# A change to a kernel

A Trainium2 kernel in raw Bass. Each change is traced through the code before it is run; then its result is given, and at the end why.

## The inputs

From the reference program:

~~~python
D_MODEL = 1024
BATCH = 1
SEQ = 512
DEPTH = 2
CHUNK = 64
N_A_LAYERS = DEPTH // 2
N_B_LAYERS = DEPTH - N_A_LAYERS
EPS = 1e-6
SGU_BLOCK = 128
SGU_WIDTH = 2 * D_MODEL
SGU_GROUPS = 8
SGU_GROUP_DIM = SGU_WIDTH // SGU_GROUPS
N_HEADS = 16
HEAD_DIM = D_MODEL // N_HEADS
Q_BLOCK = 128
N_GROUPS = 4
EXPERTS_PER_GROUP = 8
N_EXPERTS = N_GROUPS * EXPERTS_PER_GROUP
TOP_K = 2
D_EXPERT = D_MODEL // 2
EXPERT_BLOCK = 128
kernel_name = "yoco_gmlp_fox_hmoe_trunk"
_drawn_inputs = setup_inputs
def setup_inputs(seed: int = 0) -> dict:
    key = jax.random.key(seed)
    ks = jax.random.split(key, 32)
    def nrm(k, shape, scale):
        return jax.random.normal(k, shape, jnp.float32) * scale
    def gain(k, shape):
        return 1.0 + 0.02 * jax.random.normal(k, shape, jnp.float32)
    NA, NB, L = N_A_LAYERS, N_B_LAYERS, DEPTH
    return {
        "x": nrm(ks[0], (BATCH, SEQ, D_MODEL), 1.0),
        "a_norm": gain(ks[1], (NA, D_MODEL)),
        "a_w_in": nrm(ks[2], (NA, D_MODEL, 2 * SGU_WIDTH), D_MODEL ** -0.5),
        "a_b_in": nrm(ks[3], (NA, 2 * SGU_WIDTH), 0.01),
        "a_v_norm": gain(ks[4], (NA, SGU_WIDTH)),
        "a_w_s": nrm(ks[5], (NA, SGU_GROUPS, SGU_BLOCK, SGU_BLOCK), SGU_BLOCK ** -0.5),
        "a_b_s": gain(ks[6], (NA, SGU_GROUPS, SGU_BLOCK)),
        "a_w_out": nrm(ks[7], (NA, SGU_WIDTH, D_MODEL), SGU_WIDTH ** -0.5),
        "kv_norm": gain(ks[8], (D_MODEL,)),
        "kv_w": nrm(ks[9], (D_MODEL, 2 * D_MODEL + N_HEADS), D_MODEL ** -0.5),
        "kv_b_f": nrm(ks[10], (N_HEADS,), 0.01),
        "k_norm": gain(ks[11], (HEAD_DIM,)),
        "b_norm": gain(ks[12], (NB, D_MODEL)),
        "b_w_qg": nrm(ks[13], (NB, D_MODEL, 2 * D_MODEL), D_MODEL ** -0.5),
        "q_norm": gain(ks[14], (NB, HEAD_DIM)),
        "b_w_out": nrm(ks[15], (NB, D_MODEL, D_MODEL), D_MODEL ** -0.5),
        "m_norm": gain(ks[16], (L, D_MODEL)),
        "m_w_group": nrm(ks[17], (L, D_MODEL, N_GROUPS), D_MODEL ** -0.5),
        "m_b_group": nrm(ks[18], (L, N_GROUPS), 0.01),
        "m_w_expert": nrm(ks[19], (L, D_MODEL, N_EXPERTS), D_MODEL ** -0.5),
        "m_b_expert": nrm(ks[20], (L, N_EXPERTS), 0.01),
        "m_w1": nrm(ks[21], (L, N_EXPERTS, D_MODEL, D_EXPERT), D_MODEL ** -0.5),
        "m_w3": nrm(ks[22], (L, N_EXPERTS, D_MODEL, D_EXPERT), D_MODEL ** -0.5),
        "m_w2": nrm(ks[23], (L, N_EXPERTS, D_EXPERT, D_MODEL), D_EXPERT ** -0.5),
    }
def setup_inputs(seed=0):
    import zlib
    import numpy as np
    out = dict(_drawn_inputs(seed))
    spreads = {}
    factors = {'a_b_in': 2.969,
     'kv_norm': 3.213,
     'kv_b_f': 8.0,
     'k_norm': 8.0,
     'b_norm': 4.08,
     'q_norm': 5.244,
     'm_b_group': 3.181,
     'm_b_expert': 3.165}
    for name, (base, spread) in spreads.items():
        noise = np.random.default_rng([zlib.crc32(name.encode()), seed]).standard_normal(out[name].shape)
        drawn = base * np.exp(spread * noise) if base else spread * noise
        out[name] = __import__('jax').numpy.asarray(drawn.astype(out[name].dtype))
    for name, factor in factors.items():
        out[name] = (out[name] * factor).astype(out[name].dtype)
    return out
~~~

## The kernel

This version passes the check below. Parts that the changes do not touch are left out, as marked.

~~~python
from contextlib import ExitStack
import concourse.bass as bass
from concourse import mybir
F32 = mybir.dt.float32
I32 = mybir.dt.int32
BF16 = mybir.dt.bfloat16
F32R = mybir.dt.float32r
ALU = mybir.AluOpType
ACT = mybir.ActivationFunctionType
AX = mybir.AxisListType.X
P = 128
D = 1024
T = 512
NT = T // P
KD = D // P
EPS = 1e-6
# ... lines 17 to 19 left out
HEADS = 16
PAIRS = HEADS // 2
DH = D // HEADS
NG = 4
EPG = 8
NE = NG * EPG
# ... lines 26 to 28 left out
CAP = 32
CG = P // CAP
CW = D // CG
EXTRA = T // CAP - 1
SLOTS = 2 * T
MAX_ITEMS = SLOTS // CAP + NE
N_BASE = MAX_ITEMS + 4
NBUF = 3
COL = 512
# ... lines 38 to 41 left out
def trunk(nc, x_in, a_norm, a_w_in, a_b_in, a_v_norm, a_w_s, a_b_s, a_w_out, kv_norm, kv_w, kv_b_f, k_norm,
          b_norm, b_w_qg, q_norm, b_w_out, m_norm, m_w_group, m_b_group, m_w_expert, m_b_expert,
          m_w1, m_w3, m_w2, out):
    with ExitStack() as ctx:
        def sb(name, shape, dt=F32):
            return ctx.enter_context(nc.sbuf_tensor(name, shape, dt))
        def sem(name):
            return ctx.enter_context(nc.semaphore(name))
# ... lines 50 to 56 left out
        X = sb("X", [P, NT, D])
# ... lines 58 to 60 left out
        gain = sb("gain", [P, D])
        h_tok = H[:, :].rearrange("p (t g k r) -> p t g k r", t=NT, g=CG, k=KD)
        hT = H[:, :].rearrange("p (k n) -> p k n", k=KD)
        TILE = KD * COL
# ... lines 65 to 68 left out
        ring = [EB[1][:, s * TILE:(s + 1) * TILE].rearrange("p (k n) -> p k n", k=KD) for s in range(2)]
        ring_lo = [EB_r[1][:, s * TILE:(s + 1) * TILE].rearrange("p (k n) -> p k n", k=KD) for s in range(2)]
        ring_hi = [EB_r[0][:, s * TILE:(s + 1) * TILE].rearrange("p (k n) -> p k n", k=KD) for s in range(2)]
# ... lines 72 to 83 left out
        V = EB[2][:, 2 * TILE:3 * TILE].rearrange("p (t n) -> p t n", t=NT)
# ... lines 85 to 90 left out
        hrow = [scr(s * D, (s + 1) * D).rearrange("p (k q) -> p k q", k=KD) for s in range(2)]
# ... lines 92 to 102 left out
        xT = scr(CW, 2 * CW).rearrange("p (k c) -> p k c", k=KD)
# ... lines 104 to 107 left out
        S = scr(6 * CW - P, 6 * CW).rearrange("p (c j) -> p c j", c=NT)
        slot_w = scr(6 * CW, 6 * CW + MAX_ITEMS)
# ... lines 110 to 113 left out
        y_parts = SCR_r[:, Y0:Y0 + 4 * CW].rearrange("p (i k n) -> p i k n", i=2, k=2)
# ... lines 115 to 125 left out
        both = route(2 * NT * NE).rearrange("p (k t n) -> p k t n", k=2, t=NT)
# ... lines 127 to 142 left out
        pos_i = sb("pos_i", [P, 8], I32)
        slot_p = sb("slot_p", [P, 1])
        item_slot = sb("item_slot", [P, N_BASE])
        n0_i = sb("n0_i", [1, NE + 2], I32)
        ss = sb("ss", [P, NT])
        rms = sb("rms", [P, NT])
        rinv = sb("rinv", [P, NT])
        vss = sb("vss", [P, NT, 4])
        hss = sb("hss", [P, 2, 8])
        hr = sb("hr", [P, 2, 8])
        nmx = sb("nmx", [P, 3, 2])
        rsum = sb("rsum", [P, 3, 2])
        rrec = sb("rrec", [P, 3, 2])
        eps = sb("eps", [P, 1])
        cols_raw = sb("cols_raw", [N_COLS, P])
        cols = sb("cols", [P, N_COLS])
# ... lines 159 to 164 stand in the diff
        wr = sb("wr", [P, KD, NR])
        br = sb("br", [P, NR])
        ident = sb("ident", [P, P])
        tri = sb("tri", [P, P])
        tri_cap = sb("tri_cap", [NE, NE])
        tri_in = sb("tri_in", [P, P])
        ones = sb("ones", [P, P])
        ident_b = sb("ident_b", [P, P], BF16)
        mask_b = sb("mask_b", [P, P], BF16)
        iota_m = sb("iota_m", [P, NE])
        iota_c = sb("iota_c", [P, CAP])
        thr = sb("thr", [P, EXTRA + 1])
        ps_four = [ctx.enter_context(nc.psum_tensor(f"ps{i}", [P, 4 * COL], F32)) for i in range(2)]
        ps = [ps_four[i // 4][:, i % 4 * COL:(i % 4 + 1) * COL] for i in range(8)]
# ... lines 179 to 186 left out
        w_hi = sem("w_hi")
        w_lo = sem("w_lo")
        h_lo = sem("h_lo")
        acc_ready = sem("acc_ready")
        dve_step = sem("dve_step")
        act_step = sem("act_step")
        norm = {}
        for n in ("a", "kv", "b"):
# ... lines 195 to 200 stand in the diff
        a_diag = sem("a_diag")
        a_bc_done = sem("a_bc_done")
        u_scaled = sem("u_scaled")
        router_scaled = sem("router_scaled")
        router_ht_v = sem("router_ht_v")
# ... lines 206 to 219 left out
        x_moe = sem("x_moe")
# ... lines 221 to 227 left out
        end_moved = sem("end_moved")
# ... lines 229 to 231 left out
        for l in range(2):
# ... lines 233 to 236 left out
            moe[l]["w13"] = sems(f"moe{l}_w13_", NBUF)
            moe[l]["w2"] = sems(f"moe{l}_w2_", NBUF)
        v_out = sem("v_out")
# ... lines 240 to 248 left out
        f_ready = sem("f_ready")
# ... lines 250 to 277 left out
        T_V, T_U, T_O, T_K, T_VV, T_Q, T_G, T_WO = 0, 4, 8, 12, 14, 16, 18, 20
        G_V, G_U, G_K, G_VV, G_Q, G_WO = 0, 16, 32, 40, 48, 56
        def split_no(i):
            return i if i < T_G else i - (T_WO - T_G)
# ... lines 282 to 289 left out
        def slot(e):
            return (e + 1) % NBUF
        block = ctx.enter_context(nc.Block())
        @block.sync
        def _(sp):
            def load_tile(i):
# ... lines 296 to 304 left out
                sp.dma_start(ring[i % 2], tiles[i]).then_inc(tile_loaded[i % 2], 16)
# ... lines 306 to 337 left out
            for t in range(NT):
                sp.dma_start(X[:, t, :], x_in[0, t * P:(t + 1) * P, :]).then_inc(x_loaded[t], 16)
# ... lines 340 to 351 left out
            for i in range(T_K, T_K + 2):
                sp.dma_start(ring[i % 2], tiles[i]).then_inc(tile_loaded[i % 2], 16)
# ... lines 354 to 363 left out
            for t in range(NT):
                sp.wait_ge(x_moe, NT + t + 1)
                sp.dma_start(out[0, t * P:(t + 1) * P, :], X[:, t, :]).then_inc(stored, 16)
            sp.wait_ge(stored, 16 * NT)
        @block.gpsimd
        def _(pool):
# ... lines 370 to 397 left out
            g.affine_select(out=tri_cap[:, :], in_=tri_cap[:, :], compare_op=ALU.is_ge, fill=0.0, base=-1,
                            pattern=[[1, NE]], channel_multiplier=-1).then_inc(const_ready, 1)
# ... lines 400 to 403 left out
            def load_gain(n, src):
                pool.dma_start(gain[:, :], src.partition_broadcast(P)).then_inc(norm[n]["gain"], 16)
# ... lines 406 to 418 left out
            def item_tables(l):
# ... lines 420 to 423 left out
                for k in range(2):
                    g.memset(y_parts[:, :, k, :].bitcast(F32), 0.0).then_inc(m["y_lo" if k else "y_hi"], 1)
# ... lines 426 to 443 left out
            pool.dma_start(wf[:, :, :], kv_w.rearrange("(k p) n -> p k n", p=P)[:, :, 2 * D:2 * D + HEADS])\
                .then_inc(col_loaded, 16)
            pool.dma_start(bf_bc[:, :], kv_b_f.partition_broadcast(P)).then_inc(col_loaded, 16)
            for i in range(2, 4):
                pool.wait_ge(z_ready, 4 * (i - 1) + 1)
                pool.dma_start(b_v[i % 2], a_b_in[0, WIDTH + COL * i:WIDTH + COL * (i + 1)].partition_broadcast(P))\
                    .then_inc(bv_loaded[i % 2], 16)
            load_router(0)
            pool.wait_ge(norm["a"]["hrow"], NT)
            load_gain("kv", kv_norm)
            pool.wait_ge(wst_ready, 2)
            scale_router(0)
            item_tables(0)
# ... lines 457 to 462 stand in the diff
        @block.scalar
        def _(act):
            a = nc.scalar
            done = [0]
            def then(ins):
                done[0] += 1
                ins.then_inc(act_step, 1)
                act.wait_ge(act_step, done[0])
            def block_stats(n, t, ready):
                act.wait_ge(*ready(t))
                then(a.activation(junk, X[:, t, :], ACT.Square, accum_out=ss[:, t:t + 1]))
                a.activation(rms[:, t:t + 1], ss[:, t:t + 1], ACT.Sqrt, bias=eps[:, :], scale=1.0 / D)\
                    .then_inc(norm[n]["rms"], 1)
            def row_sums(n, ready):
                for t in range(NT):
                    block_stats(n, t, ready)
            def turned_hi(n, t):
                for h in range(2):
                    act.wait_ge(norm[n]["tr"], 2 * t + h + 1)
                    a.activation(hT_hi[:, 4 * h:4 * h + 4, t * P:(t + 1) * P],
                                 turn_bank(n, t, h)[:, :].rearrange("p (k n) -> p k n", k=4), ACT.Copy)\
                        .then_inc(norm[n]["ht"], 1)
# ... lines 485 to 487 left out
            def split_hi(j, loads, q0=0, q1=4):
                act.wait_ge(tile_loaded[j], 16 * loads)
                for q in range(q0, q1):
                    a.activation(ring_hi[j][:, 2 * q:2 * q + 2, :], ring[j][:, 2 * q:2 * q + 2, :], ACT.Copy)\
                        .then_inc(w_hi, 1)
            def split_tile(i, q0=0, q1=4):
                split_hi(i % 2, i // 2 + 1, q0, q1)
            def moe_act(l, ready):
                m = moe[l]
                for t in range(NT):
                    act.wait_ge(*ready(t))
                    done[0] += 1
                    a.activation(router_junk, X[:, t, :], ACT.Square, accum_out=ss[:, t:t + 1]).then_inc(act_step, 1)
                    if t >= 2:
                        act.wait_ge(m["logits"], t - 1)
                    act.wait_ge(norm[f"m{l}"]["tr"], 2 * t + 2)
                    a.activation(hTc[t % 2][:, 4:8, :], ps[3][:, :].rearrange("p (k n) -> p k n", k=4), ACT.Copy)\
                        .then_inc(norm[f"m{l}"]["ht"], 1)
                    act.wait_ge(act_step, done[0])
                    a.activation(rms[:, t:t + 1], ss[:, t:t + 1], ACT.Sqrt, bias=eps[:, :], scale=1.0 / D)\
                        .then_inc(norm[f"m{l}"]["rms"], 1)
                    act.wait_ge(router_rinv, NT * l + t + 1)
                    a.activation(h_tok[:, t], X[:, t, :].rearrange("p (g r k) -> p g k r", g=CG, k=KD), ACT.Copy,
                                 scale=rinv[:, t:t + 1]).then_inc(router_rows, 1)
# ... lines 512 to 516 left out
                total = act.value_load(n0_i[0:1, NE:NE + 1], min_val=1, max_val=MAX_ITEMS)
                act.wait_ge(slot_w_done, 2 * l + 1)
                a.activation(slot_w, ps[6][:, 0:MAX_ITEMS], ACT.Copy).then_inc(slot_w_done, 1)
                act.wait_ge(slot_w_done, 2 * l + 2)
                with act.Fori(0, total) as n:
# ... lines 522 to 524 left out
                    a.activation(y_parts[:, bass.ds(n & 1, 1), 0, :], ps[2][:, CW:2 * CW].unsqueeze(1), ACT.Copy,
                                 scale=slot_w[:, bass.ds(n, 1)]).then_inc(m["y_hi"], 1)
            act.dma_start(gain[:, :], a_norm[0].partition_broadcast(P)).then_inc(norm["a"]["gain"], 16)
            act.wait_ge(const_ready, 6)
            a.activation(junk[:, 0:1], eps[:, :], ACT.Sqrt).then_inc(act_step, 1)
# ... lines 530 to 534 left out
            with act.Fori(0, 2) as r:
                for j in range(2):
                    for t in range(NT):
# ... lines 538 to 541 left out
                        a.activation(junk[:, 0:COL], v_t, ACT.Square,
                                     accum_out=vss[:, t, bass.ds(r * 2 + j, 1)]).then_inc(vr_ready, 1)
# ... lines 544 to 546 left out
            then(a.activation(rms[:, :], ss[:, :], ACT.Sqrt, bias=eps[:, :], scale=1.0 / WIDTH))
            a.activation(junk[:, 0:1], rms[:, 0:1], ACT.Copy).then_inc(vr_ready, 1)
            act.wait_ge(wst_ready, 2)
            for c in range(NC):
                g = G_U + c
                act.wait_ge(u_scaled, c + 1)
                a.activation(u_tmp[c % 4], u_tmp[c % 4], ACT.Gelu_apprx_tanh, bias=b_u[:, c:c + 1])\
                    .then_inc(u_ready, 1)
                if c % 4 == 1:
                    split_tile(T_U + c // 4 + 1)
# ... lines 557 to 570 stand in the diff
                    act.wait_ge(acc_ready, g + 1)
                    if q >= 2:
# ... lines 573 to 579 stand in the diff
                    if j in splits:
                        split_tile(splits[j])
                put_heads(r, 7, gain_col, dst)
            def put_heads(r, j, gain_col, dst):
                q = 8 * r + j
                t, c = j % NT, 4 * (j // NT)
                act.wait_ge(kn_tr, q + 1)
                a.activation(dst[:, c:c + 4, t * P:(t + 1) * P],
# ... lines 588 to 594 stand in the diff
            split_tile(T_VV + 1)
            split_tile(T_Q)
            transposed_rows("b")
            act.wait_ge(cumT_done, 1)
            a.activation(junk[0:HEADS, 0:T], ps[6][0:HEADS, :], ACT.Copy, scale=-1.0).then_inc(ncum_ready, 1)
            act.wait_ge(ncum_ready, 1)
            act.dma_start(ncum_rows, junk[0:HEADS, 0:T]).then_inc(ncum_stored, 16)
# ... lines 602 to 610 left out
            for u in range(PAIRS * NT + 2):
                if u < PAIRS * NT:
                    w = (u % NT + 1) * P
                    for h in range(2):
                        act.wait_ge(s_max, 2 * u + h + 1)
                        a.activation(Pr[:, u % 3, h, 0:w], Pr[:, u % 3, h, 0:w], ACT.Exp, scale=-1.0,
                                     bias=nmx[:, u % 3, h:h + 1],
# ... lines 618 to 620 left out
                if u < PAIRS * NT and u % NT == NT - 1:
                    c = u // NT
                    act.wait_ge(g_done, c + 1)
                    a.activation(GT[:, c, :], ps[7][:, :], ACT.Tanh, scale=0.5).then_inc(g_out, 1)
# ... lines 625 to 637 left out
        def _(dve):
            v = nc.vector
            done = [0]
            def then(ins):
                done[0] += 1
                ins.then_inc(dve_step, 1)
                dve.wait_ge(dve_step, done[0])
            def scaled_rows(n, dst, stats=True, combine=None, after=None, blocks=range(NT)):
                m = norm[n]
                dve.wait_ge(m["gain"], 16)
                for t in blocks:
                    if combine is not None:
                        combine(t)
                    if stats:
                        dve.wait_ge(m["rms"], t + 1)
                        then(v.reciprocal(rinv[:, t:t + 1], rms[:, t:t + 1]))
                    if dst is hrow and t >= 2:
                        dve.wait_ge(m["tr"], 2 * t - 2)
                    if dst is hrow:
                        v.scalar_tensor_tensor(hrow[t % 2].rearrange("p k q -> p (k q)"), X[:, t, :], rinv[:, t:t + 1],
                                               gain[:, :], ALU.mult, ALU.mult).then_inc(m["hrow"], 1)
                    else:
                        v.scalar_tensor_tensor(h_tok[:, t], X[:, t, :].rearrange("p (q k) -> p k q", k=KD),
                                               rinv[:, t:t + 1], gain[:, :].rearrange("p (q k) -> p k q", k=KD),
                                               ALU.mult, ALU.mult).then_inc(m["hrow"], 1)
                    if after is not None and t >= 1:
                        after(t - 1)
            def rows_lo(n, t):
                for h in range(2):
                    dve.wait_ge(norm[n]["ht"], 2 * t + h + 1)
                    v.tensor_tensor(hT_lo[:, 4 * h:4 * h + 4, t * P:(t + 1) * P],
                                    turn_bank(n, t, h)[:, :].rearrange("p (k n) -> p k n", k=4),
                                    hT_hi[:, 4 * h:4 * h + 4, t * P:(t + 1) * P].bitcast(F32), ALU.subtract).then_inc(h_lo, 1)
            def split_lo(j, number, q0=0, q1=4):
                for q in range(q0, q1):
                    dve.wait_ge(w_hi, 4 * number + q + 1)
                    v.tensor_tensor(ring_lo[j][:, 2 * q:2 * q + 2, :], ring[j][:, 2 * q:2 * q + 2, :],
                                    ring_hi[j][:, 2 * q:2 * q + 2, :].bitcast(F32), ALU.subtract).then_inc(w_lo, 1)
            def split_tile(i, q0=0, q1=4):
                split_lo(i % 2, split_no(i), q0, q1)
            def bc(ap, n):
                return ap.unsqueeze(2).to_broadcast([P, NT, n])
            def over_t(ap, n):
                return ap.unsqueeze(1).to_broadcast([P, NT, n])
# ... lines 682 to 687 left out
            def select(n, m, k, link):
# ... lines 689 to 692 left out
                v.tensor_tensor(S, eqs[:, 0], eqs[:, 1], ALU.add).then_inc(m["sel"], 1)
            def moe_dve(l):
# ... lines 695 to 698 left out
                v.tensor_tensor(ohg, glog, bc(gmax, NG), ALU.subtract).then_inc(route_exp_in, 1)
# ... lines 700 to 705 left out
                v.tensor_tensor(msum, oh[0], oh[1], ALU.add).then_inc(lists_in, 1)
                v.tensor_tensor(dexp, m2, m1, ALU.subtract).then_inc(route_exp_in, 1)
# ... lines 708 to 713 left out
                v.tensor_copy(cntb[0:NE, :], cn[0:NE, 1:2].to_broadcast([NE, P])).then_inc(lists_in, 1)
# ... lines 715 to 721 left out
                v.tensor_copy(n0_i[0:1, 0:NE + 1], ps[6][0:1, 8:8 + NE + 1]).then_inc(m["tables"], 1)
                slots_at = ps[5][:, 0:NT * NE].unsqueeze(1).to_broadcast([P, 2, NT * NE])
                then(v.tensor_tensor(both.rearrange("p k t n -> p k (t n)"), both.rearrange("p k t n -> p k (t n)"),
                                     slots_at, ALU.mult))
                v.tensor_reduce(pos[:, :], both.rearrange("p k t n -> p (k t) n"), AX, ALU.add).then_inc(pos_ready, 1)
# ... lines 727 to 731 left out
                then(v.tensor_tensor(pos_item, pos[:, :], pos_slot, ALU.subtract))
                v.tensor_tensor(slot_hot, pos_slot.unsqueeze(2).to_broadcast([P, 2 * NT, CAP]),
                                iota_c[:, :].unsqueeze(1).to_broadcast([P, 2 * NT, CAP]), ALU.is_equal).then_inc(hot, 1)
                then(v.tensor_tensor(item_hot, pos_item.unsqueeze(2).to_broadcast([P, 2 * NT, MAX_ITEMS]),
                                     item_slot[:, 2:2 + MAX_ITEMS].unsqueeze(1).to_broadcast([P, 2 * NT, MAX_ITEMS]),
# ... lines 737 to 743 stand in the diff
                    dve.wait_ge(m["xg"], n + 1)
                    v.tensor_tensor(xT, xg, gpk[:, l, :].unsqueeze(2).to_broadcast([P, KD, CAP]), ALU.mult)\
                        .then_inc(m["xT"], 1)
                def spread_tokens(dst, which, items, link, ready):
                    toks = [pos_row[:, k, bass.ds(which * 2 * P, 2 * P)] for k in range(2)]
                    for i in range(2):
                        link(v.tensor_scalar(dst[:, i, :], toks[0], item_slot[:, bass.ds(items[i] + 2, 1)], None,
                                             ALU.is_equal), i)
                    for i in range(2):
                        v.scalar_tensor_tensor(dst[:, i, :], toks[1], item_slot[:, bass.ds(items[i] + 2, 1)],
                                               dst[:, i, :].bitcast(F32), ALU.is_equal, ALU.add).then_inc(ready, 1)
                turn_item(0)
                select(1, m, 0, lambda ins, k: then(ins))
                dve.wait_ge(slot_w_done, 2 * l + 1)
                for k in range(2):
                    dve.wait_ge(row_done, 2 * l + k + 1)
                    then(v.tensor_scalar(pos_row[:, k, :], ps[(4, 7)[k]][:, :], slot_p[:, :], None, ALU.subtract))
                spread_tokens(spread_end, 0, (total - 2 + (total & 1), total - 1 + (total & 1)), lambda ins, i: then(ins),
# ... lines 762 to 778 stand in the diff
                        if k >= 2:
# ... lines 780 to 792 stand in the diff
                X_t = X[:, t, :].rearrange("p (g n) -> p g n", g=CG)
                v.tensor_tensor(X_t, X_t, moved[1 - t // 2][:, :, t % 2, :], ALU.add).then_inc(x_moe, 1)
            def router_blocks(l, add):
                m = moe[l]
                def logits_of(t):
                    dve.wait_ge(m["logits"], t + 1)
                    then(v.scalar_tensor_tensor(lg[:, t, :], logit_bank[l][:, t * NR:(t + 1) * NR], rinv[:, t:t + 1],
                                                br[:, :], ALU.mult, ALU.add))
                dve.wait_ge(col_loaded, 16 * N_COL_LOADS)
                dve.wait_ge(m["router_loaded"], 64)
                for t in range(NT):
                    add(1, t)
                    if t >= 1:
                        logits_of(t - 1)
                    dve.wait_ge(norm[f"m{l}"]["tr"], 2 * t + 1)
                    v.tensor_copy(hTc[t % 2][:, 0:4, :], ps[2][:, :].rearrange("p (k n) -> p k n", k=4))\
                        .then_inc(router_ht_v, 1)
                    dve.wait_ge(norm[f"m{l}"]["rms"], t + 1)
                    v.reciprocal(rinv[:, t:t + 1], rms[:, t:t + 1]).then_inc(router_rinv, 1)
# ... lines 812 to 817 left out
            dve.wait_ge(norm["a"]["gain"], 16)
            for t in range(NT):
                dve.wait_ge(x_loaded[t], 16)
                if t >= 2:
                    dve.wait_ge(norm["a"]["tr"], 2 * t - 2)
                v.tensor_tensor(hrow[t % 2].rearrange("p k q -> p (k q)"), X[:, t, :], gain[:, :], ALU.mult)\
                    .then_inc(norm["a"]["hrow"], 1)
# ... lines 825 to 828 left out
            for t in range(NT):
                dve.wait_ge(norm["a"]["rms"], t + 1)
                v.reciprocal(rinv[:, t:t + 1], rms[:, t:t + 1]).then_inc(a_rinv, 1)
            dve.wait_ge(a_rinv, NT)
            dve.wait_ge(norm["a"]["tr"], 2 * NT)
            for t in range(NT):
                v.tensor_scalar(a_diag_rows[:, t, :], ident[:, :], rinv[:, t:t + 1], None, ALU.mult).then_inc(a_diag, 1)
# ... lines 836 to 852 left out
            v.tensor_reduce(ss[:, :], vss[:, :, :], AX, ALU.add).then_inc(wsts_ready, 1)
# ... lines 854 to 856 left out
            for t in range(NT):
                v.tensor_scalar(wsTs[:, t], wsT, rinv[:, t:t + 1], None, ALU.mult).then_inc(wsts_ready, 1)
# ... lines 859 to 861 left out
            def scale_u(c):
                dve.wait_ge(acc_ready, G_U + c + 1)
                v.tensor_tensor(u_tmp[c % 4], ps[(G_U + c) % 2][:, :], rinv_bc, ALU.mult).then_inc(u_scaled, 1)
# ... lines 865 to 874 left out
            for c in range(NC):
# ... lines 876 to 882 left out
                v.tensor_tensor(vg_lo[c // 8][:, :, c % 8 * P:(c % 8 + 1) * P], u3, hi.bitcast(F32), ALU.subtract)\
                    .then_inc(gated, 1)
                if 2 <= c < NC - 2:
                    scale_u(c + 2)
                    if (c + 2) % 4 == 1:
                        split_tile(T_U + (c + 2) // 4 + 1)
            split_tile(T_O + 1)
            split_tile(T_O + 2)
            def add_mixed(n, t):
                if t < NT:
                    dve.wait_ge(out_done, 8 * n + 4 + t + 1)
                    v.tensor_tensor(X[:, t, n * COL:(n + 1) * COL], X[:, t, n * COL:(n + 1) * COL], ps[4 + t][:, :],
                                    ALU.add).then_inc(x_mixed, 1)
            for t in range(NT):
                add_mixed(0, t)
# ... lines 898 to 918 stand in the diff
                    dve.wait_ge(sq_ready, q + 1)
                    v.tensor_reduce(hss[:, q % 2, :], sq[q % 2].rearrange("p (h d) -> p h d", h=8), AX, ALU.add)\
                        .then_inc(hss_ready, 1)
                    dve.wait_ge(hrms_ready, q + 1)
                    then(v.reciprocal(hr[:, q % 2, :], hr[:, q % 2, :]))
                    if q >= 2:
                        dve.wait_ge(kn_tr, q - 1)
                    v.tensor_tensor(kn[q % 2].rearrange("p (h d) -> p h d", h=8),
                                    ps[g % 2][:, :].rearrange("p (h d) -> p h d", h=8),
                                    hr[:, q % 2, :].unsqueeze(2).to_broadcast([P, 8, DH]), ALU.mult)\
                        .then_inc(kn_ready, 1)
                    if j in splits:
                        split_tile(splits[j])
# ... lines 932 to 946 stand in the diff
                    dve.wait_ge(f_ln, 1)
                    v.tensor_tensor(lf[:, 0, :], lf[:, 2, :], lf[:, 1, :], ALU.subtract).then_inc(lf_ready, 1)
                if j == 6:
                    scaled_rows("b", hrow, stats=False, blocks=(0, 1))
            scaled_rows("b", hrow, stats=False, combine=lambda t: rows_lo("b", 0) if t == NT - 1 else None,
                        blocks=(2, 3))
# ... lines 953 to 955 left out
            v.tensor_copy(lf[:, 1, :], ps[7][:, 0:NT * HEADS]).then_inc(cum_ready, 1)
            then(v.tensor_scalar(kq_gain[:, 1:2], kq_gain[:, 1:2], DH ** -0.5, None, ALU.mult))
            head_norms(1, G_Q, {1: T_Q + 1})
            n_units = PAIRS * NT
            for u in range(n_units + 4):
                if u < n_units:
                    i, c = u % NT, u // NT
                    w = (i + 1) * P
                    if c == 0:
                        dve.wait_ge(acc_ready, G_Q + 8)
                        v.tensor_tensor(hT[:, 2 * i:2 * i + 2, :], hT_hi[:, 2 * i:2 * i + 2, :].bitcast(F32),
                                        hT_lo[:, 2 * i:2 * i + 2, :].bitcast(F32), ALU.add).then_inc(h_lo, 1)
# ... lines 968 to 979 left out
                if 1 <= u <= n_units:
# ... lines 981 to 984 left out
                    for h in range(2):
                        v.tensor_scalar(Pr[:, q % 3, h, 0:w], Pr[:, q % 3, h, 0:w], rrec[:, q % 3, h:h + 1], 0.5,
                                        ALU.mult, ALU.mult).then_inc(p_ready, 1)
# ... lines 988 to 993 left out
                if u >= 4 and (u - 4) % NT == NT - 1:
# ... lines 995 to 999 left out
                    v.tensor_tensor(GT_lo[:, c, :], QT[:, c, :], GT_hi[:, c, :].bitcast(F32), ALU.subtract).then_inc(o_gated, 1)
            def add_attended(n, t):
                if t < NT:
                    g = G_WO + 4 * n + t
                    dve.wait_ge(acc_ready, g + 1)
                    v.tensor_tensor(X[:, t, n * COL:(n + 1) * COL], X[:, t, n * COL:(n + 1) * COL], ps[g % 2][:, :],
                                    ALU.add).then_inc(x_attn, 1)
# ... lines 1007 to 1015 left out
        def _(pe):
# ... lines 1017 to 1023 left out
                return mm(o, left[1], right[0], start=False, stop=stop)
            def h_part(k, t=None):
                at_t = slice(0, T) if t is None else slice(t * P, (t + 1) * P)
                return hT_hi[:, k, at_t], hT_lo[:, k, at_t]
            def w_part(j, k, a=0, b=COL):
# ... lines 1029 to 1035 stand in the diff
                    if t >= TURN[n]:
                        pe.wait_ge(h_lo, H_LO[n] + 2 * (t - TURN[n]) + h + 1)
                    for j in range(4):
                        last = nc.tensor.transpose(turn_bank(n, t, h)[:, j * P:(j + 1) * P],
                                                   hrow[t % 2][:, 4 * h + j, :], ident[:, :])
                    last.then_inc(norm[n]["tr"], 1)
            def turn_router_rows(l, t):
                m = moe[l]
                pe.wait_ge(x_mixed if l == 0 else x_attn, NT + t + 1)
                for h in range(2):
                    if t >= 1:
                        pe.wait_ge(*((router_ht_v, NT * l + t) if h == 0 else (norm[f"m{l}"]["ht"], t)))
                    for j in range(4):
                        k = 4 * h + j
                        last = nc.tensor.transpose(ps[2 + h][:, j * P:(j + 1) * P], X[:, t, k * P:(k + 1) * P],
                                                   ident[:, :])
                    last.then_inc(norm[f"m{l}"]["tr"], 1)
            def router_logits(l, t):
# ... lines 1054 to 1056 left out
                for k in range(KD):
                    if k == 0:
                        pe.wait_ge(router_ht_v, NT * l + t + 1)
                    if k == 4:
                        pe.wait_ge(norm[f"m{l}"]["ht"], t + 1)
# ... lines 1062 to 1091 left out
            def moe_pe(l):
# ... lines 1093 to 1108 left out
                def move(banks, sides):
                    for t in range(2):
                        for i in range(2):
                            for k in range(2):
                                for g in range(CG):
                                    rows = slice(g * CAP, (g + 1) * CAP)
                                    last = mm(moved[banks][:, g, t, :], sides[rows, i, t * P:(t + 1) * P],
                                              y_parts[rows, i, k, :], start=i == 0 and k == 0, stop=i == 1 and k == 1)
                    return last
                def move_items(n):
                    pe.wait_ge(m["spread"], 2 * n + 2)
                    pe.wait_ge(m["y_hi"], n + 1)
                    pe.wait_ge(m["y_lo"], n + 1)
                    pe.wait_ge(m["added"], n + 1)
                    move(1, spread).then_inc(m["moved"], 1)
                def gather(n):
                    pe.wait_ge(m["sel"], n + 1)
                    for c in range(NT):
                        for g in range(CG):
# ... lines 1128 to 1135 stand in the diff
                            for g in range(CG):
                                last = mm(ps[0][g * CAP:(g + 1) * CAP, 0:2 * P].rearrange("p (w n) -> p w n", w=2),
# ... lines 1138 to 1144 stand in the diff
                            for g in range(CG):
                                last = mm(ps[2][g * CAP:(g + 1) * CAP, CW:2 * CW], hidT[:, c, :],
                                          w2_sb[s][:, c, g * CW:(g + 1) * CW], start=c == 0, stop=c == KE - 1)
                        last.then_inc(m["down"], 1)
                def start_of(e):
                    return pe.value_load(n0_i[0:1, bass.ds(e, 1)], min_val=0, max_val=MAX_ITEMS - 1)
                def end_of(e):
                    return pe.value_load(n0_i[0:1, bass.ds(e + 1, 1)], min_val=1, max_val=MAX_ITEMS)
                keep_busy(7, 10)
                pe.wait_ge(m["tables"], 1)
                first_end = pe.value_load(n0_i[0:1, 1:2], min_val=1, max_val=MAX_ITEMS)
                pe.wait_ge(router_rows, NT * l + NT)
                gather(0)
# ... lines 1158 to 1164 left out
                for i in range(2 * NT):
                    for g in range(CG):
                        last = mm(ps[6][g * CAP:(g + 1) * CAP, 0:MAX_ITEMS], slot_hot[:, i, :], item_hot[:, i, :],
                                  start=i == 0, stop=i == 2 * NT - 1)
                last.then_inc(slot_w_done, 1)
                expert(slot(0), 1, 0, first_end)
                with pe.Fori(0, (NE - 2) // NBUF) as r:
                    ended = start_of(r * NBUF + 1)
# ... lines 1173 to 1185 stand in the diff
                move(0, spread).then_inc(end_moved, 1)
            pe.wait_ge(const_ready, 6)
            for t in range(NT):
                transpose_dense_rows("a", t)
                keep_busy(1, (0, 4, 6, 16)[t])
            with pe.Fori(0, 2) as r:
                for j in range(2):
                    for t in range(NT):
# ... lines 1194 to 1196 left out
                        for k in range(KD):
                            if t == 0 and k % 2 == 0:
                                pe.wait_ge(w_lo, 8 * r + 4 * j + k // 2 + 1)
# ... lines 1200 to 1238 left out
                            last = split_product(ps[4 + t][:, :], (vg_hi[:, t, kc * P:(kc + 1) * P],
                                                                   vg_lo[c][:, t, k * P:(k + 1) * P]),
                                                 w_part(i % 2, k), c == 0 and k == 0, c == 1 and k == KD - 1)
                        last.then_inc(out_done, 1)
            router_end(0)
            moe_pe(0)
            for t in range(2):
                transpose_dense_rows("kv", t)
            keep_busy(0, 12)
            def turn_heads(q):
                pe.wait_ge(kn_ready, q + 1)
                if q >= 2:
                    pe.wait_ge(kn_out, q - 1)
                for c in range(4):
                    last = nc.tensor.transpose(ps[4 + q % 2][:, c * P:(c + 1) * P], kn[q % 2][:, c * P:(c + 1) * P],
                                               ident[:, :])
                last.then_inc(kn_tr, 1)
            def project_heads(n, i0, g0, r, bank_free):
                for i in range(2):
                    for t in range(NT):
# ... lines 1259 to 1262 left out
                        for k in range(KD):
                            if n == "kv" and i == 0 and t + 2 < NT and k == 4:
# ... lines 1265 to 1274 left out
            def free_vv(g):
                j = g - G_VV
                pe.wait_ge(*((kn_ready, 7 + j) if j < 2 else (v_out, j - 1)))
            def free_q(g):
                j = g - G_Q
                pe.wait_ge(*((v_out, 7 + j) if j < 2 else (kn_ready, 8 + j - 1)))
# ... lines 1281 to 1391 left out
~~~

## The check

Each version is built for the chip and then run in the instruction-level simulator with its race detector on. The run must end, and the outputs must be finite and agree with the reference within bounds. A version can fail by a data race, a semaphore race, a deadlock, NaN or inf, wrong values, a read of memory that it has not written, or a refusal by the build. The simulator fills memory that was never written with NaN and refuses most reads of bytes that still belong to an earlier tile.

## Change 1, to the kernel above

~~~diff
--- before.py
+++ after.py
@@ -159,6 +159,7 @@
         b_u, v_gain, kq_gain = cols[:, 0:NC], cols[:, NC:2 * NC], cols[:, 2 * NC:2 * NC + 2]
         m_gain = [cols[:, 2 * NC + 2 + l * KD:2 * NC + 2 + (l + 1) * KD] for l in range(2)]
         gpk = sb("gpk", [P, 2, KD])
+        k_eps = sb("k_eps", [P, NT])
         wf = sb("wf", [P, KD, HEADS])
         bf_bc = sb("bf_bc", [P, HEADS])
         lf = sb("lf", [P, 3, NT * HEADS])
@@ -195,6 +196,8 @@
             norm[n] = {k: sem(f"{n}_{k}") for k in ("gain", "hrow", "tr", "ht")}
             if n != "b":
                 norm[n]["rms"] = sem(f"{n}_rms")
+        kv_split = sem("kv_split")
+        kv_rinv = sem("kv_rinv")
         for n in ("m0", "m1"):
             norm[n] = {k: sem(f"{n}_{k}") for k in ("rms", "tr", "ht")}
         a_rinv = sem("a_rinv")
@@ -457,6 +460,10 @@
             pool.wait_ge(moe[0]["xg"], 1)
             load_router(1)
             scale_router(1)
+            for q in range(4):
+                pool.wait_ge(w_hi, 4 * split_no(T_K) + q + 1)
+                g.tensor_tensor(ring_lo[0][:, 2 * q:2 * q + 2, :], ring[0][:, 2 * q:2 * q + 2, :],
+                                ring_hi[0][:, 2 * q:2 * q + 2, :].bitcast(F32), ALU.subtract).then_inc(kv_split, 1)
             pool.wait_ge(norm["kv"]["hrow"], NT)
             load_gain("b", b_norm[0])
             item_tables(1)
@@ -557,14 +564,15 @@
             for i in range(T_O + 1, T_K):
                 split_tile(i)
             moe_act(0, lambda t: (x_mixed, 4 + t + 1))
-            for t in range(2):
-                block_stats("kv", t, lambda t: (x_moe, t + 1))
-            turned_hi("kv", 0)
-            split_tile(T_K)
-            for t in range(1, NT):
-                if t + 1 < NT:
-                    block_stats("kv", t + 1, lambda t: (x_moe, t + 1))
+            split_tile(T_K, 0, 2)
+            then(a.activation(rms[:, 0:1], eps[:, :], ACT.Sqrt))
+            for t in range(NT):
                 turned_hi("kv", t)
+                if t == 0:
+                    split_tile(T_K, 2, 4)
+                else:
+                    block_stats("kv", t - 1, lambda t: (x_moe, t + 1))
+            block_stats("kv", NT - 1, lambda t: (x_moe, t + 1))
             def head_norms(r, g0, gain_col, dst, splits):
                 for j in range(8):
                     g, q = g0 + j, 8 * r + j
@@ -573,7 +581,9 @@
                         act.wait_ge(hss_ready, q - 1)
                     a.activation(sq[q % 2], ps[g % 2][:, :], ACT.Square).then_inc(sq_ready, 1)
                     act.wait_ge(hss_ready, q + 1)
-                    a.activation(hr[:, q % 2, :], hss[:, q % 2, :], ACT.Sqrt, bias=eps[:, :], scale=1.0 / DH)\
+                    act.wait_ge(kv_rinv, NT + 1)
+                    a.activation(hr[:, q % 2, :], hss[:, q % 2, :], ACT.Sqrt, scale=1.0 / DH,
+                                 bias=eps[:, :] if r else k_eps[:, j % NT:j % NT + 1])\
                         .then_inc(hrms_ready, 1)
                     if j >= 1:
                         put_heads(r, j - 1, gain_col, dst)
@@ -588,7 +598,7 @@
                              ps[4 + q % 2][:, :].rearrange("p (c n) -> p c n", c=4), ACT.Copy,
                              scale=kq_gain[:, gain_col:gain_col + 1]).then_inc(kn_out, 1)
             head_norms(0, G_K, 0, KT, {0: T_K + 1, 5: T_VV})
-            act.wait_ge(f_ready, 1)
+            act.wait_ge(f_ready, NT)
             then(a.activation(lf[:, 1, :], lf[:, 0, :], ACT.Abs))
             then(a.activation(lf[:, 1, :], lf[:, 1, :], ACT.Exp, scale=-1.0))
             a.activation(lf[:, 1, :], lf[:, 1, :], ACT.Ln, bias=1.0).then_inc(f_ln, 1)
@@ -737,7 +747,7 @@
                                      ALU.is_equal))
                 v.tensor_tensor(item_hot, item_hot, w12[:, :].unsqueeze(2).to_broadcast([P, 2 * NT, MAX_ITEMS]),
                                 ALU.mult).then_inc(hot, 1)
-                total = dve.value_load(n0_i[0:1, NE:NE + 1], min_val=1, max_val=MAX_ITEMS)
+                total = dve.value_load(n0_i[0:1, NE:NE + 1], min_val=NE, max_val=MAX_ITEMS)
                 def turn_item(n):
                     dve.wait_ge(m["gath"], n + 1)
                     v.transpose(xg.rearrange("p k c -> p (k c)"), ps[1][:, 0:CW]).then_inc(m["xg"], 1)
@@ -762,17 +772,26 @@
                               end_spread)
                 dve.wait_ge(slot_w_done, 2 * l + 2)
                 v.memset(cn[:, 0:1], 0.0).then_inc(m["added"], 1)
-                with dve.Fori(0, total) as n:
+                def gate_item(n):
                     dve.wait_ge(m["silu"], n + 1)
                     v.tensor_tensor(hid.rearrange("p (c r) -> p r c", c=KE), silu.rearrange("p (r c) -> p r c", c=KE),
                                     ps[0][:, P:2 * P].rearrange("p (r c) -> p r c", c=KE), ALU.mult).then_inc(m["hid"], 1)
                     dve.wait_ge(m["hid"], n + 1)
                     v.transpose(hidT.rearrange("p k c -> p (k c)"), hid).then_inc(m["hidT"], 1)
+                def add_items(n):
                     dve.wait_ge(m["moved"], n + 1)
                     for t in range(2):
                         X_t = X[:, bass.ds((n & 1) * 2 + t, 1), :].rearrange("p a (g n) -> p (a g) n", g=CG)
                         add = v.tensor_tensor(X_t, X_t, moved[1][:, :, t, :], ALU.add)
                     add.then_inc(m["added"], 1)
+                def rest_of_rows(n):
+                    dve.wait_ge(m["y_hi"], n + 2)
+                    v.scalar_tensor_tensor(y_parts[:, bass.ds(n & 1, 1), 1, :], ps[2][:, CW:2 * CW].unsqueeze(1),
+                                           slot_w[:, bass.ds(n, 1)], y_parts[:, bass.ds(n & 1, 1), 0, :].bitcast(F32),
+                                           ALU.mult, ALU.subtract).then_inc(m["y_lo"], 1)
+                with dve.Fori(0, total - 1) as n:
+                    gate_item(n)
+                    add_items(n)
                     turn_item(n + 1)
                     def link(ins, k):
                         ins.then_inc(m["step"], 1)
@@ -780,13 +799,13 @@
                             dve.wait_ge(m["step"], 4 * n + k)
                     spread_tokens(spread, (n + 1) & 1, (n - 1 + ((n + 1) & 1), n - 1 + (n & 1)),
                                   lambda ins, i: link(ins, i + 1), m["spread"])
-                    dve.wait_ge(m["y_hi"], n + 2)
-                    v.scalar_tensor_tensor(y_parts[:, bass.ds(n & 1, 1), 1, :], ps[2][:, CW:2 * CW].unsqueeze(1),
-                                           slot_w[:, bass.ds(n, 1)], y_parts[:, bass.ds(n & 1, 1), 0, :].bitcast(F32),
-                                           ALU.mult, ALU.subtract).then_inc(m["y_lo"], 1)
+                    rest_of_rows(n)
                     select(n + 2, m, 0, lambda ins, k: link(ins, k + 2))
+                gate_item(total - 1)
+                add_items(total - 1)
                 spread_tokens(spread, 1, (total - (total & 1), total - 2 + ((total + 1) & 1)), lambda ins, i: then(ins),
                               end_spread)
+                rest_of_rows(total - 1)
             def add_moved(l, t):
                 m = moe[l]
                 dve.wait_ge(end_moved, 2 * l + t // 2 + 1)
@@ -898,21 +917,32 @@
             split_tile(T_O + 3)
             router_blocks(0, add_mixed)
             moe_dve(0)
+            dve.wait_ge(norm["kv"]["gain"], 16)
+            def gained_row(t):
+                dve.wait_ge(x_moe, t + 1)
+                if t == 1:
+                    dve.wait_ge(end_moved, 2)
+                if t >= 2:
+                    dve.wait_ge(norm["kv"]["tr"], 2 * t - 2)
+                v.tensor_tensor(hrow[t % 2].rearrange("p k q -> p (k q)"), X[:, t, :], gain[:, :], ALU.mult)\
+                    .then_inc(norm["kv"]["hrow"], 1)
             for t in range(2):
                 add_moved(0, t)
-            dve.wait_ge(x_moe, 2)
-            scaled_rows("kv", hrow, blocks=(0,))
+            for t in range(2):
+                gained_row(t)
             for t in range(2, NT):
                 add_moved(0, t)
-            dve.wait_ge(x_moe, NT)
-            scaled_rows("kv", hrow, blocks=(1,))
-            split_tile(T_K, 0, 2)
             rows_lo("kv", 0)
-            split_tile(T_K, 2, 4)
+            gained_row(2)
             rows_lo("kv", 1)
+            gained_row(3)
             for t in range(2, NT):
-                scaled_rows("kv", hrow, blocks=(t,))
                 rows_lo("kv", t)
+            for t in range(NT):
+                dve.wait_ge(norm["kv"]["rms"], t + 1)
+                v.reciprocal(rinv[:, t:t + 1], rms[:, t:t + 1]).then_inc(kv_rinv, 1)
+            v.tensor_scalar(k_eps[:, :], ss[:, :], EPS / D, EPS * EPS, ALU.mult, ALU.add).then_inc(kv_rinv, 1)
+            dve.wait_ge(kv_rinv, NT + 1)
             def head_norms(r, g0, splits):
                 for j in range(8):
                     g, q = g0 + j, 8 * r + j
@@ -932,15 +962,16 @@
             head_norms(0, G_K, {0: T_K + 1, 5: T_VV})
             dve.wait_ge(f_done, 1)
             f3 = lf[:, 0, :].rearrange("p (t n) -> p t n", t=NT)
-            v.tensor_tensor(f3, ps[6][:, 0:NT * HEADS].rearrange("p (t n) -> p t n", t=NT),
-                            over_t(bf_bc[:, :], HEADS), ALU.add).then_inc(f_ready, 1)
-            dve.wait_ge(f_ready, 1)
+            for t in range(NT):
+                v.scalar_tensor_tensor(f3[:, t, :], ps[6][:, t * HEADS:(t + 1) * HEADS], rinv[:, t:t + 1], bf_bc[:, :],
+                                       ALU.mult, ALU.add).then_inc(f_ready, 1)
+            dve.wait_ge(f_ready, NT)
             then(v.tensor_scalar(lf[:, 2, :], lf[:, 0, :], 0.0, None, ALU.min))
             for j in range(8):
                 g = G_VV + j
                 dve.wait_ge(acc_ready, g + 1)
-                v.tensor_copy(V[:, j % NT, (j // NT) * COL:(j // NT + 1) * COL], ps[g % 2][:, :])\
-                    .then_inc(v_out, 1)
+                v.tensor_scalar(V[:, j % NT, (j // NT) * COL:(j // NT + 1) * COL], ps[g % 2][:, :],
+                                rinv[:, j % NT:j % NT + 1], None, ALU.mult).then_inc(v_out, 1)
                 if j % 4 == 1:
                     split_tile(T_VV + j // 4 + 1)
                 if j == 3:
@@ -1029,7 +1060,10 @@
                 return ring_hi[j][:, k, a:b], ring_lo[j][:, k, a:b]
             def wait_split(i, k, first_group):
                 if first_group and k % 2 == 0:
-                    pe.wait_ge(w_lo, 4 * split_no(i) + k // 2 + 1)
+                    if i == T_K:
+                        pe.wait_ge(kv_split, k // 2 + 1)
+                    else:
+                        pe.wait_ge(w_lo, 4 * (split_no(i) - (i > T_K)) + k // 2 + 1)
             def transpose_dense_rows(n, t):
                 pe.wait_ge(norm[n]["hrow"], t + 1)
                 for h in range(2):
@@ -1128,8 +1162,11 @@
                             last = mm(ps[1][g * CAP:(g + 1) * CAP, 0:CW], S[:, c, :],
                                       H[:, c * D + g * CW:c * D + (g + 1) * CW], start=c == 0, stop=c == NT - 1)
                     last.then_inc(m["gath"], 1)
-                def expert(s, loads, r0, r1):
+                def expert(s, loads, r0, r1, gather_first=False):
                     with pe.Fori(r0, r1) as n:
+                        if gather_first:
+                            pe.wait_ge(m["xT"], n + 1)
+                            gather(n + 1)
                         pe.wait_ge(m["w13"][s], 32 * loads)
                         pe.wait_ge(m["xT"], n + 1)
                         for k in range(KD):
@@ -1138,7 +1175,8 @@
                                           xT[:, k, :], w13_sb[s][:, :, k, g * P:(g + 1) * P], start=k == 0, stop=k == KD - 1)
                         last.then_inc(m["up"], 1)
                         move_items(n)
-                        gather(n + 1)
+                        if not gather_first:
+                            gather(n + 1)
                         pe.wait_ge(m["hidT"], n + 1)
                         pe.wait_ge(m["w2"][s], 16 * loads)
                         for c in range(KE):
@@ -1173,13 +1211,12 @@
                     for s in range(NBUF):
                         first, ended = ended, end_of(r * NBUF + s + 1)
                         expert(slot(s + 1), r + (s + 1) // NBUF + 1, first, ended)
-                total = pe.value_load(n0_i[0:1, NE:NE + 1], min_val=1, max_val=MAX_ITEMS)
+                total = pe.value_load(n0_i[0:1, NE:NE + 1], min_val=NE, max_val=MAX_ITEMS)
                 keep_busy(0, 12, CW)
-                expert(slot(NE - 1), (NE - 1) // NBUF + 1, start_of(NE - 1), total)
+                expert(slot(NE - 1), (NE - 1) // NBUF + 1, start_of(NE - 1), total, gather_first=True)
                 pe.wait_ge(m["y_hi"], total + 1)
                 pe.wait_ge(m["y_lo"], total + 1)
                 pe.wait_ge(m["added"], total + 1)
-                pe.wait_ge(m["xT"], total + 1)
                 pe.wait_ge(end_spread, 4 * l + 2)
                 move(1, spread_end).then_inc(end_moved, 1)
                 pe.wait_ge(end_spread, 4 * l + 4)
~~~

### Trace

1. Hunks in order.
   - `k_eps` [P,4] in SBUF and semaphores `kv_split`, `kv_rinv` are added.
   - Pool takes over the low split of tile T_K in `ring_lo[0]`.
   - ACT splits T_K before the kv rows and moves the kv statistics later.
   - `head_norms` on ACT uses `k_eps` as bias. `f_ready` counts to NT.
   - DVE `total` has minimum NE. The item loop runs `total - 1` trips plus a tail.
   - The kv rows become `X * gain`, two of them before `add_moved(0, 2)`. `rinv` is applied later to f and V.
   - PE waits on `kv_split` for T_K and on `w_lo` less 4 afterwards. The last expert gathers first, and the final `xT` wait goes.

2. Item counts, with total = 40. `sel`: `select(0)`, `select(1)` and 39 in the loop give 41. The last PE gather, `gather(40)`, waits `sel` 41, which is met. `xT`: `turn_item(0)` plus 39 gives 40, and the largest PE wait is 40. `spread`: trip 38 ends at 2*38+4 = 80, and `move_items(39)` waits 80. `added`: 1 + 39 + 1 = 41 = total+1. `y_lo`: 1 + 40 = 41. `end_spread`: 2 early and 2 in the tail, 4 in all. Every final wait is reached.

3. Does gathering first expose `xT` or bank 1? At item n PE waits `xT` n+1, raised after DVE has read `ps[1]` for n, so `gather(n+1)` may write. `turn_item(n+1)` needs `gath` n+2, which now arrives before up(n) has read `xT`. The closing line is in `add_items(n)`: `dve.wait_ge(m["moved"], n + 1)`. PE issues that move after up(n), and the Trainium skill on TensorE says matmuls complete in program order. S is safe too: `select(n+2)` follows `turn_item(n+1)`, which waited for `gather(n+1)`. For n = 31, `gather(32)` needs `sel` 33, from DVE trip 30, whose needs end with down(30), earlier on PE. No cycle.

4. Tail hazards. The last write to `spread` follows `moved` = total. `rest_of_rows(total - 1)` waits `y_hi` total+1 and also sits behind `moved`. PE waits `y_lo` total+1 before the end move. Closed.

5. Minimum NE. PE used `start_of` up to MAX_ITEMS-1 and `end_of` with minimum 1. MAX_ITEMS = SLOTS/CAP + NE and EXTRA = T/CAP - 1 fit one item per expert plus extras. The table's arithmetic is left out; the printed constants agree with NE as a floor.

6. T_K split. `split_no(12)` = 12; Pool waits `w_hi` 49..52. ACT issues 49, 50 straight after the MoE, 51, 52 after `turned_hi("kv", 0)`. `ring_hi[0]` is in EB[0], used last by expert 29 (slot 0). ACT has passed the last item's output, whose PE work follows expert 29. PE waits `kv_split` 1..4. For T_K+1, DVE raises `w_lo` 49..52 and PE waits 4*(13-1)+1..4 = 49..52. Pool reads and writes SBUF only.

7. Numerics. With unscaled K, sqrt(m + EPS/rinv²) is required; 1/rinv² = ss/D + EPS, so the bias is ss*EPS/D + EPS², exactly `k_eps`. Index `j % NT` is the row block. V and f get `rinv[:, t]`, and b rows still find it in `rinv`. `ss` is read after kv `rms` reaches 4, and each `rms` follows the `then` on `ss`. ACT waits `kv_rinv` 5 before reading `k_eps`. The Sqrt into `rms[:, 0:1]` follows the old reciprocal through the `router_rinv` wait. Values agree.

8. SBUF under the new rows. `hrow[0]` is scr 0..1024, `hrow[1]` 1024..2048, over S (1408..1536) and `slot_w` (1536..). `gained_row(0)` follows `end_moved` 1, after `gather(total)` on PE. `gained_row(1)` adds `dve.wait_ge(end_moved, 2)`, after the last move has read `spread` and `y_parts`. `gained_row(2)` waits `tr` 2, `gained_row(3)` waits `tr` 4. SBUF is ordered.

9. PSUM under the same reordering. `moved[b][:, g, t, :]` is 4*2*256 = 2048 fp32, four banks. `moved[1]` is used while `ps[0]`, `ps[1]`, `ps[2]` hold the running item, so it must be banks 4..7 and `moved[0]` banks 0..3. DVE reads `moved[0]` in `add_moved(0, 2)` and `add_moved(0, 3)`. Who may write banks 0..3 then? Before, `scaled_rows("kv", hrow, blocks=(1,))` stood after those adds and `dve.wait_ge(x_moe, NT)`, so `hrow` = 2 told PE that `moved[0]` was read. Now `gained_row(1)` raises `hrow` to 2 first.

10. PE after `move(0, spread)`: `transpose_dense_rows("kv", 0)` waits `hrow` 1, row 1 waits `hrow` 2, then `keep_busy(0, 12)`. Its body is left out, but the sibling `keep_busy(0, 12, CW)` and `keep_busy(1, ...)` read as a bank number and a count first, so it writes `ps[0]`. Does anything hold it? The `end_moved` wait orders PE's move before DVE, not DVE's read before PE's next write. The `h_lo` wait applies only if t >= TURN["kv"]; two rows turned ahead and `t + 2 < NT` in `project_heads` point to TURN = 2, so rows 0 and 1 skip it. If TURN were 1, row 1 would wait for `rows_lo("kv", 0)`, which DVE issues after both adds, and that would close it. The value is not printed.

11. The interleaving: DVE finishes `gained_row(1)` and starts the adds over 1024 columns of banks 0..3. PE does eight transposes and starts on bank 0. The projection into `ps[0]` itself needs the low rows and is late enough; the filler matmuls are not. Row 1's own turn banks may be among 0..3 as well. The Trainium skill on PSUM says a TensorE write and a VectorE read in one bank and quadrant collide.

12. Weighing. Counts, arithmetic, split handover and SBUF reuse close. The exposed point is bank 0 of `moved[0]`, whose guard was the position of kv row 1 after `x_moe` NT. Nothing printed replaces it unless TURN["kv"] is 1. Forecast: the race detector reports PE writing a bank that DVE still reads; wrong values would be only its consequence.

Verdict before the run: it fails with a data race (chance of passing: 42 in 100).

### Result

The version failed with a data race.

~~~text
PsumBankConflict: PSUM bank conflict (core 0): PE WRITE(ps0) and the earlier DVE READ(ps0) both use PSUM bank 0, partitions 0-31, and nothing orders them: the earlier instruction is DVE instruction #927 and engine PE is only synchronized with DVE instructions through #925.
Prior Instruction I-2245 : DVE TensorTensor wait:S[end_moved]>=2 out=[dt.float32@X_set+3072:[[4096, 128], [1, 1024]]] in=[dt.float32@X_set+3072:[[4096, 128], [1, 1024]], dt.float32@ps0_set+256:[[2048, 128], [512, 4], [1, 256]]] op=AluOpType.add  update:S[x_moe]++1
Current Instruction I-5638 :  PE Matmult out=[dt.float32@ps0_set:[[2048, 128], [1, 128]]] in=[dt.float32@tri_in_set:[[128, 128], [1, 128]], dt.float32@tri_set:[[128, 128], [1, 128]]] start_tensor_calc=True stop_tensor_calc=True tile_size=(128, 128) tile_position=(0, 0) 
~~~

## Trying a fix

Step 10 found it. DVE #927 reads X at 3072, which is `add_moved(0, 3)`; PE, synchronized only through #925, writes `ps0` with a 128-column filler, `keep_busy(0, 12)`. That filler needs a wait for `x_moe` at NT; the two transposes before it drew no report.

~~~diff
--- before.py
+++ after.py
@@ -1282,4 +1282,5 @@
             for t in range(2):
                 transpose_dense_rows("kv", t)
+            pe.wait_ge(x_moe, NT)
             keep_busy(0, 12)
             def turn_heads(q):
~~~

`x_moe` reaches NT only with `add_moved(0, 3)`, so the filler and all later PE writes follow both reads of `moved[0]`. Those adds need only `end_moved` 2, which PE has already raised, so the wait closes no cycle. Layer 1 raises the count later, after the increments counted here. The remaining risk is a second fault in the parts not yet run, above all any left-out waits on `w_lo`, whose counts would now fall short by 4 after T_K. Chance of passing: 77 in 100.

The patched version passed the check.

The run confirms that `pe.wait_ge(x_moe, NT)` cures the fault: the filler now follows DVE's reads of `moved[0]`. The patched version was not run on a chip. It gives up the overlap of the filler with the last two adds and keeps the early `gained_row(1)`. The wait could also stand before the transposes, at the cost of holding them too. The forecast's risk over `w_lo` was a guess at left-out lines; no such fault showed. The "two transposes" named before the run are two calls of `transpose_dense_rows`, of eight transposes each.

## Why change 1 failed

In the passing kernel, `scaled_rows("kv", hrow, blocks=(1,))` stood behind `dve.wait_ge(x_moe, NT)`, so `hrow` = 2 also certified that `moved[0]` had been read.

The deciding rule is in the Trainium skill on PSUM: a TensorE write and a VectorE read of one bank and quadrant must be ordered. On a chip an overlap raises `PSUM_COLLISION` and can corrupt the read. Harm on a chip is possible; the failing version was not run on one.

The trace in hindsight. The forecast was right, and by the real cause. Steps 9 to 11 decided it, and they hold.

Step 10 rested on left-out lines, the body of `keep_busy` and the value of TURN["kv"]. The message settles both as far as needed: the filler writes `ps0`, and PE holds no later DVE wait, so row 1 did not wait for `rows_lo("kv", 0)`. Steps 2, 5 and 8 also leaned on unprinted starting counts, table code or the place of `y_parts`. Step 1 is wrong in one detail: ACT splits only the first half of T_K before the kv rows, and the second half after `turned_hi("kv", 0)`, as step 6 has it.

Step 11 left open whether the turn banks of row 1 conflict too. The patched version keeps those transposes before the new wait and passes, so the checker finds no such race.

To carry over. When a change issues a semaphore-raising instruction earlier on its engine, list what else its old position certified, such as a finished PSUM read, and check every later access on the waiting engine that relied on it, filler matmuls included.
